# A change to a kernel

A Trainium2 kernel in raw Bass. Each change is traced through the code before it is run; then its result is given, and at the end why.

## The inputs

From the reference program:

~~~python
D_MODEL = 1024
BATCH = 1
SEQ = 1024
DEPTH = 2
GRID_W = 64
CTX_LEN = 256
CHUNK = 64
LN_EPS = 1e-5
GLA_WIDTH = D_MODEL // 2
GLA_HEADS = 4
GLA_DV = GLA_WIDTH // GLA_HEADS
GLA_DK = GLA_DV // 2
GLA_GATE_RANK = 16
GLA_GATE_NORM = 16.0
GLA_SIZES = (GLA_HEADS * GLA_DK, GLA_HEADS * GLA_DK, GLA_WIDTH, GLA_WIDTH, GLA_GATE_RANK, GLA_GATE_RANK)
GLA_COLS = sum(GLA_SIZES)
RWKV_WIDTH = D_MODEL // 2
RWKV_HEAD_DIM = 64
RWKV_HEADS = RWKV_WIDTH // RWKV_HEAD_DIM
RWKV_DECAY_RANK = 64
RWKV_ICLR_RANK = 64
RWKV_DECAY_SCALE = 0.6065306597
RWKV_GN_EPS = 64e-5
RWKV_SIZES = (RWKV_WIDTH, RWKV_WIDTH, RWKV_WIDTH, RWKV_WIDTH, RWKV_DECAY_RANK, RWKV_DECAY_RANK, RWKV_ICLR_RANK, RWKV_ICLR_RANK)
RWKV_COLS = sum(RWKV_SIZES)
EVEN_IN = GLA_COLS + RWKV_COLS
EVEN_OUT = GLA_WIDTH + RWKV_WIDTH
MLSTM_INNER = 2 * D_MODEL
MLSTM_HEADS = 4
MLSTM_DH = MLSTM_INNER // MLSTM_HEADS
QKV_BLOCK = 4
CONV_K = 3
kernel_name = 'hybrid_gla_rwkv7_mlstm_prefix_flow_block'
~~~

The reference program's inputs, by name, type and shape:

~~~text
x: float32 [1, 1024, 1024]
c: float32 [1, 1024]
ctx: float32 [1, 256, 1024]
c_ctx: float32 [1024]
mod_w: float32 [2, 1024, 3072]
mod_b: float32 [2, 3072]
ln_g: float32 [2, 1024]
ln_b: float32 [2, 1024]
e_w_in: float32 [1, 1024, 3872]
e_w_out: float32 [1, 1024, 1024]
gla_wa2_f: float32 [1, 16, 256]
gla_ba_f: float32 [1, 256]
gla_wa2_b: float32 [1, 16, 256]
gla_ba_b: float32 [1, 256]
gla_norm_g: float32 [1, 128]
rwkv_mu: float32 [1, 2304]
rwkv_w0_f: float32 [1, 512]
rwkv_ww2_f: float32 [1, 64, 512]
rwkv_w0_b: float32 [1, 512]
rwkv_ww2_b: float32 [1, 64, 512]
rwkv_a0_f: float32 [1, 512]
rwkv_wa2_f: float32 [1, 64, 512]
rwkv_a0_b: float32 [1, 512]
rwkv_wa2_b: float32 [1, 64, 512]
rwkv_k_k: float32 [1, 512]
rwkv_k_a: float32 [1, 512]
rwkv_r_k: float32 [1, 512]
rwkv_gn_g: float32 [1, 512]
rwkv_gn_b: float32 [1, 512]
o_w_in: float32 [1, 1024, 4096]
o_w_out: float32 [1, 2048, 1024]
ml_conv_w: float32 [1, 3, 3, 1, 2048]
ml_conv_b: float32 [1, 2048]
ml_wq: float32 [1, 512, 4, 4]
ml_wk: float32 [1, 512, 4, 4]
ml_wv: float32 [1, 512, 4, 4]
ml_wi_f: float32 [1, 6144, 4]
ml_bi_f: float32 [1, 4]
ml_wf_f: float32 [1, 6144, 4]
ml_bf_f: float32 [1, 4]
ml_wi_b: float32 [1, 6144, 4]
ml_bi_b: float32 [1, 4]
ml_wf_b: float32 [1, 6144, 4]
ml_bf_b: float32 [1, 4]
ml_norm_g: float32 [1, 2048]
ml_skip: float32 [1, 2048]
~~~

## The kernel

This version passes the check below. Parts that the changes do not touch are left out, as marked.

~~~python
from contextlib import ExitStack, contextmanager
import numpy as np
import concourse.bass as bass
from concourse import mybir
F32 = mybir.dt.float32
F32R = mybir.dt.float32r
I32 = mybir.dt.int32
ALU = mybir.AluOpType
ACT = mybir.ActivationFunctionType
P = 128
D = 1024
CTX = 256
SEQ = 1024
T = CTX + SEQ
# ... lines 15 to 17 left out
CH = 128
NCH = T // CH
CTXCH = CTX // CH
# ... lines 21 to 24 left out
HALF = DEC * CH / 2
# ... lines 26 to 34 left out
ORDER = [list(range(NCH)), list(range(CTXCH - 1, -1, -1)) + list(range(NCH - 1, CTXCH - 1, -1))]
LEVELS = [64, 32, 16, 8, 4, 2, 1]
FINE = [16, 8, 4, 2, 1]
def constants():
# ... lines 39 to 52 left out
    c["keep"] = np.broadcast_to((np.arange(T) % CH != 0).astype(one), (P, T))
# ... lines 54 to 92 left out
def after(names, name):
    return names.index(name) + 1
# ... lines 95 to 103 left out
TILE_PARAMS = 12
# ... lines 105 to 107 left out
def group_rows(g):
    return slice(32 * g, 32 * g + 32)
# ... lines 110 to 117 left out
        last = pe.transpose(G.PS[:, bank + i // 4, (i % 4) * P:(i % 4 + 1) * P], modrow[:, i * P:(i + 1) * P], G.c("ident"))
# ... lines 119 to 123 left out
def gate_matmul(pe, G, out, modrow, w, piece):
    g, at, n, _ = GATE_PIECES[piece]
    q = slice(32 * g, 32 * g + 2)
# ... lines 127 to 143 left out
        PS = G.PS
# ... lines 145 to 237 left out
    PS = G.PS
# ... lines 239 to 282 left out
def project_split(pe, PS, bank, wh, wl, hh, hl, pieces, at=0):
    for off, n in pieces:
        t = slice(at + off, at + off + n)
# ... lines 286 to 290 left out
def flat(PS, bank, rows=P, n=T):
# ... lines 292 to 331 left out
def count(tiles, n):
    return tiles.index(n) + 1
def values_phase(nc, A, G, hi, lo, free, win, w, wh, wl, wvh, wvl, wlr):
# ... lines 335 to 338 left out
    PS = G.PS
    sems = ("w_in0 w_in1 hi_ok lo_pool lr_ps lg_ok m_in0 m_in1 mod_k zeroed modb_in mod_row vec_ps vec_sb gate_ps gate_sb "
            "v_ps v_sb v_out0 v_out1 small step")
    with phase(nc, sems) as (block, s):
        w_in, m_in, v_out = [s["w_in0"], s["w_in1"]], [s["m_in0"], s["m_in1"]], [s["v_out0"], s["v_out1"]]
        def part(q):
            return slice(q * P, (q + 1) * P)
# ... lines 346 to 377 left out
        def _(pe):
# ... lines 379 to 390 left out
            for m in range(NCH):
                t = slice(m * CH, (m + 1) * CH)
# ... lines 393 to 450 left out
def project_phase(nc, A, G, xnat, hi, lo, LW, LA):
    win = A.p["e_w_in"][0].rearrange("(k p) n -> p k n", p=P)
    with ExitStack() as ctx:
# ... lines 454 to 474 left out
        more = sb("pair_bufs", [P, 6, T])
        bufs = [free[:, (2 + i) * T:(3 + i) * T] for i in range(6)] + [more[:, i] for i in range(6)]
# ... lines 477 to 481 left out
        PS = G.PS
        def col(p, j):
            return G.vc[:, p * NPAIR + j:p * NPAIR + j + 1]
# ... lines 485 to 487 left out
        def out(n):
            kind = TILES0[n][0]
            return {"wl": LW, "al": LA}[kind][:] if kind in ("wl", "al") else outs[:, STORED0.index(n) % OUTS0]
# ... lines 491 to 493 left out
        def pieces(i):
            off, m = PIECES[i]
            return slice(off, off + m), m
# ... lines 497 to 499 left out
        last = len(TILES0) - 1
        sems = ("w_in0 w_in1 hi_ok lo_ok prod evicted mixed posted stored0 stored1 step consts lr_in k_in r_in v_in "
                "pp_ps by_act by_dve sq_ok c_ok ln_ok root e_ok pl_ok ready0 ready1 rk_ok kh_ok st0 st1 st_pl st_bonus pstep half_ok")
        with phase(nc, sems) as (block, s):
# ... lines 504 to 512 left out
            def slot_free(eng, n):
                m = STORED0.index(n)
                if m >= OUTS0:
                    eng.wait_ge(stored[m % OUTS0], 16 * (m // OUTS0))
            def in_memory(eng, n):
                m = STORED0.index(n)
                eng.wait_ge(stored[m % OUTS0], 16 * (m // OUTS0 + 1))
            def piece_of(name, p, i):
                x = PREP_SEQ.index((name, p, i))
                return x, 6 + x % 2
            @block.sync
            def _(sp):
                def put(p, d, at, x):
                    at += P * d - S_AT
                    sp.dma_start(A.in_d[p].rearrange("c p n -> p c n")[:, :, at:at + P], x.rearrange("p (c t) -> p c t", t=CH)).then_inc(st[d], 16)
                def prep_io(n):
# ... lines 529 to 531 left out
                    if k == 0:
                        if p < 4:
                            if p:
                                sp.wait_ge(s["pp_ps"], PREP_SEQ.index(("a1", p - 1, 2)) + 1)
# ... lines 536 to 538 left out
                        if p:
# ... lines 540 to 544 left out
                            sp.wait_ge(s["by_dve"], BY_DVE.index(("bonus", p - 1, 2)) + 1)
# ... lines 546 to 560 left out
                for n in range(last + 1):
# ... lines 562 to 567 left out
                    if n - 1 in STORED0:
                        made(sp, n - 1)
                        sp.dma_start(dest(n - 1), out(n - 1)).then_inc(stored[STORED0.index(n - 1) % OUTS0], 16)
                made(sp, last)
                sp.dma_start(dest(last), out(last)).then_inc(stored[STORED0.index(last) % OUTS0], 16)
# ... lines 573 to 579 left out
            def _(pe):
                def prep_product(name, p):
                    for i in range(3):
                        x, bank = piece_of(name, p, i)
                        t, m = pieces(i)
                        if x >= 2:
                            before = PREP_SEQ[x - 2]
                            if before in BY_ACT:
                                pe.wait_ge(s["by_act"], BY_ACT.index(before) + 1)
                            else:
                                pe.wait_ge(s["by_dve"], BY_DVE.index(before) + 1)
                        if name[0] in "wa":
                            d = int(name[1])
                            q = slice(64 * d, 64 * d + 64)
# ... lines 594 to 621 left out
            def _(act):
# ... lines 623 to 632 left out
                def sigmoids(p, d):
                    if p:
                        act.wait_ge(st[d], 64 * p)
                    for name, dst, j in ((f"w{d}", sg[d], J_W0 + d), (f"a{d}", aa[d], J_A0 + d)):
                        for i in range(3):
# ... lines 638 to 640 left out
                            act.activation(dst[:, t], PS[:, bank, 0:m], ACT.Sigmoid, bias=col(p, j)).then_inc(s["by_act"], 1)
                def exponents(p):
# ... lines 643 to 645 left out
                    for d in range(2):
                        act.wait_ge(s["c_ok"], 2 * p + d + 1)
                        act.activation(kt[d], rt[d], ACT.Exp, scale=DEC, bias=half[:, 1:2])
                        ends = rt[d].rearrange("p (c t) -> p c t", t=CH)[:, :, (CH - 1) * (1 - d)]
# ... lines 650 to 653 left out
                def prep(n):
# ... lines 655 to 659 left out
                    if k == 2:
                        act.wait_ge(s["by_dve"], BY_DVE.index(("ksum", p, 2)) + 1)
# ... lines 662 to 665 left out
                for n in range(last + 1):
# ... lines 667 to 672 left out
                    if n in MIXED0:
                        m = MIXED0.index(n)
# ... lines 675 to 691 left out
            def _(dve):
# ... lines 693 to 707 left out
                def decay(p, d):
                    dve.wait_ge(s["by_act"], BY_ACT.index((f"a{d}", p, 2)) + 1)
                    if p:
                        dve.wait_ge(st[d], 64 * p)
                    for c in range(NCH):
                        t = slice(c * CH, c * CH + CH)
# ... lines 714 to 717 left out
                def prep(n):
# ... lines 719 to 728 left out
                    if k == 1:
# ... lines 730 to 733 left out
                        link(dve.tensor_scalar(kk, K, col(p, J_KK), None, ALU.mult))
# ... lines 735 to 745 left out
                    if k == 3:
                        dve.wait_ge(s["r_in"], 16 * (p + 1))
                        dve.wait_ge(s["e_ok"], 2 * p + 1)
                        link(dve.tensor_scalar(khs, aa[0], col(p, J_KA), ka1[:, p:p + 1], ALU.mult, ALU.add))
# ... lines 750 to 756 left out
                    if k == 4:
# ... lines 758 to 763 left out
                        link(dve.tensor_scalar(aa[1], aa[1], col(p, J_KA), ka1[:, p:p + 1], ALU.mult, ALU.add))
# ... lines 765 to 770 left out
                        dve.scalar_tensor_tensor(khs, R, col(p, J_RK), khs, ALU.mult, ALU.mult).then_inc(s["rk_ok"], 1)
                for n in range(last + 1):
# ... lines 773 to 775 left out
                    m = MIXED0.index(n)
                    kind, i, _ = TILES0[n]
                    row = {"wl": 0, "al": 1}[kind] if kind in ("wl", "al") else 2 + 4 * i + "rkvg".index(kind)
# ... lines 779 to 790 left out
LOWER, UPPER = slice(0, 64), slice(64, 128)
HALVED = [(LOWER, UPPER), (UPPER, LOWER)]
CHAIN = NCH - 1
def block32(k):
    return slice(32 * k, 32 * k + 32)
def rwkv_units(nc, A, G):
    with ExitStack() as ctx:
# ... lines 798 to 809 left out
        S = sb("S_rwkv", [P, 2, NCH, 64])
# ... lines 811 to 813 left out
        PS = G.PS
# ... lines 815 to 822 left out
        def slots(n):
            return slice(HC * (n % 2), HC * (n % 2) + HC)
# ... lines 825 to 828 left out
        def pieces(i):
            off, w = PIECES[i]
            return slice(off, off + w), w
        def out_bank(m):
            return 2 + 2 * (m % HC % 2)
        with phase(nc, sems) as (block, s):
            ld = [s[f"ld{c}"] for c in range(NCH)]
            @block.sync
            def _(sp):
                def load(m):
                    n, c = chunk(m)
                    sp.dma_start(C[:, c, S_AT:S_V], A.in_d[n // 2, c]).then_inc(ld[c], 16)
                    sp.dma_start(C[:, c, S_V:S_ALL], A.v0_d[n // 2][:, c * CH:c * CH + CH]).then_inc(ld[c], 16)
# ... lines 842 to 919 left out
            def _(pe):
                def scores(m, x, bank):
                    n, c = chunk(m)
                    for d in range(2):
                        for j, y in enumerate((S_AT, S_RT)):
                            for h in range(2):
                                q = slice(64 * h, 64 * h + 64)
# ... lines 927 to 1046 left out
                def out(m):
# ... lines 1048 to 1054 left out
                    heads = [slice(0, 64), slice(64, 128)]
# ... lines 1056 to 1073 left out
                def chain(p, i):
# ... lines 1075 to 1080 left out
                    for d in range(2):
                        c = ORDER[d][i]
                        for h in range(2):
                            q = slice(64 * h, 64 * h + 64)
                            last = pe.matmul(PS[q, 7, 64 * d:64 * d + 64], GT[q, c, d], S[q, d, c], start=True, stop=True)
                    last.then_inc(s["ch_ps"], 1)
                def readout(p, i):
                    if i == 0:
                        pe.wait_ge(s["ch_sb"], CHAIN * (p + 1))
                    else:
                        pe.wait_ge(s["rd_sb"], 3 * p + i)
                    for c in range(4 * i, min(4 * i + 4, NCH)):
                        for d in range(2):
                            for h in range(2):
                                q = slice(64 * h, 64 * h + 64)
                                last = pe.matmul(PS[q, 7, (c % 4) * P:(c % 4 + 1) * P], S[q, d, c], QT[q, c, d],
                                                 start=(d == 0), stop=(d == 1))
                    last.then_inc(s["rd_ps"], 1)
# ... lines 1099 to 1128 left out
                def use_stage(n):
# ... lines 1130 to 1133 left out
                    if p is not None:
                        readout(p, 0)
                    t64(n)
                    if p is not None:
                        readout(p, 1)
                    wu(HC * n)
                    if p is not None:
                        readout(p, 2)
# ... lines 1142 to 1161 left out
                for i in range(3):
                    readout(3, i)
# ... lines 1164 to 1168 left out
            def _(act):
# ... lines 1170 to 1195 left out
                def out(m):
# ... lines 1197 to 1200 left out
                    act.activation(Y[:, c * CH:c * CH + CH], PS[:, out_bank(m) + 1, 0:P], ACT.Copy).then_inc(s["out_act"], 1)
# ... lines 1202 to 1247 left out
            def _(pool):
# ... lines 1249 to 1253 left out
                pool.memset(S[:], 0.0).then_inc(s["zero"], 1)
# ... lines 1255 to 1270 left out
            def _(dve):
# ... lines 1272 to 1320 left out
                def chain(p, i):
                    dve.wait_ge(s["ch_ps"], CHAIN * p + i + 1)
                    for d in range(2):
                        c, c1 = ORDER[d][i], ORDER[d][i + 1]
                        last = dve.scalar_tensor_tensor(S[:, d, c1], PS[:, 7, 64 * d:64 * d + 64], PL[:, p, d, c:c + 1], HS[:, c, d],
                                                        ALU.mult, ALU.add)
                    last.then_inc(s["ch_sb"], 1)
                def readout(p, i):
                    t, w = pieces(i)
                    dve.wait_ge(s["rd_ps"], 3 * p + i + 1)
                    if i == 0:
                        dve.wait_ge(s["out_act"], NCH * (p + 1))
                        if p:
                            dve.wait_ge(s["st"], 16 * p)
                    dve.tensor_tensor(yc[:, t], PS[:, 7, 0:w], Y[:, t], ALU.add).then_inc(s["rd_sb"], 1)
# ... lines 1336 to 1361 left out
                def use_stage(n):
# ... lines 1363 to 1365 left out
                    if p is not None:
                        readout(p, 0)
                    t64(n)
                    if p is not None:
                        readout(p, 1)
                        readout(p, 2)
# ... lines 1372 to 1386 left out
                for i in range(3):
                    readout(3, i)
# ... lines 1389 to 1392 left out
GLA_HEADS = 4
NLEV = len(LEVELS)
NF = len(FINE)
GLA_GROUPS = [(0, 4), (4, 4), (8, 2)]
def gla_units(nc, A, G):
    with ExitStack() as ctx:
        def sb(n, s):
            return ctx.enter_context(nc.sbuf_tensor(n, s, F32))
        wa2, lg, ba = G.wa2, G.lg, G.vc[:, V_GBA:V_GBA + GLA_HEADS]
# ... lines 1402 to 1404 left out
        sG, V, VR = sb("gla_sG", [P, 2, T]), sb("gla_V", [P, 2, NCH, P]), sb("gla_VR", [P, NCH, P])
        AT, BL = sb("gla_A", [P, 2, 2, NCH, P]), sb("gla_blocks", [P, 2, 2, NCH, 32])
        KN, S = sb("gla_KN", [P, NCH, P]), sb("S_gla", [P, NCH, P])
        tot = sb("gla_tot", [P, NCH])
        x, l, kd, qd = sb("gla_x", [P, T]), sb("gla_l", [P, T]), sb("gla_kd", [P, T]), sb("gla_qd", [P, 2, 2, T])
# ... lines 1410 to 1412 left out
        PS = G.PS
        STEPS = GLA_HEADS * NLEV
        TURNED = [(0, CTX), (CTX, T)]
        sems = ("zero s_zero eps_ok lgr_ok st_in0 st_in1 nat_in gv_in0 gv_in1 x_ps x_sb gate_ok log_ok sum_ok turned qd_ex kd_ex qd_ok kd_ok base_ps base_sb "
                "kn_ps kn_sb vr_ps vr_sb dist expd x_ok scored far_sb near_sb merged blk_sb outer chain o_ps o_sb squared var_ps ln_ok root y_ok "
                "stored0 stored1 step act_step")
        def levels(h):
            return [(h * NLEV + lv, b) for lv, b in enumerate(LEVELS)]
# ... lines 1421 to 1432 left out
        def in_block(r):
            return slice(32 * r, 32 * r + 32)
        def rows(d):
            return slice(64 * d, 64 * d + 64)
        def at(d, n):
            return ORDER[d][n]
        with phase(nc, sems) as (block, s):
# ... lines 1440 to 1442 left out
            def _(sp):
# ... lines 1444 to 1447 left out
                    for d in range(2):
                        sp.dma_start(nat[rows(d), 0], A.gq_d[h // 2][rows(h % 2)]).then_inc(s["nat_in"], 16)
                    sp.dma_start(nat[rows(1), 1], A.gk_d[h // 2][rows(h % 2)]).then_inc(s["nat_in"], 16)
                def load_gv(h):
                    sp.dma_start(sG[:, h % 2], A.gg_d[h]).then_inc(gv_in[h % 2], 16)
                    sp.dma_start(V[:, h % 2], A.gv_d[:, :, P * h:P * (h + 1)]).then_inc(gv_in[h % 2], 16)
                load_nat(0)
                for h in range(2):
                    load_st(h)
                for h in range(2):
                    load_gv(h)
                for h in range(GLA_HEADS):
                    if h + 1 < GLA_HEADS:
                        sp.wait_ge(s["turned"], 4 * (h + 1))
                        sp.wait_ge(s["qd_ok"], h + 1)
                        load_nat(h + 1)
                    if h:
                        sp.wait_ge(s["y_ok"], h)
                        sp.dma_start(A.yT_d[h - 1], o[:, (h - 1) % 2]).then_inc(stored[(h - 1) % 2], 16)
                        if h + 1 < GLA_HEADS:
                            load_gv(h + 1)
                    if h + 2 < GLA_HEADS:
                        sp.wait_ge(s["x_ok"], NLEV * (h + 1))
                        sp.wait_ge(s["kd_ok"], h + 1)
                        sp.wait_ge(s["base_ps"], h + 1)
                        load_st(h + 2)
                h = GLA_HEADS - 1
                sp.wait_ge(s["y_ok"], h + 1)
                sp.dma_start(A.yT_d[h], o[:, h % 2]).then_inc(stored[h % 2], 16)
                for i in range(2):
                    sp.wait_ge(stored[i], 32)
            @block.tensor
            def _(pe):
# ... lines 1481 to 1486 stand in the diff
                        pe.matmul(PS[rows(0), prep_bank(i), 0:m], wa2[:, h, rows(0)], lg[:, off:off + m], start=True, stop=True)
                        if h == 0 and i == 0:
                            pe.wait_ge(s["lgr_ok"], 2)
                        pe.matmul(PS[rows(1), prep_bank(i), 0:m], wa2[:, h, rows(1)], lgr[:, off:off + m], start=True, stop=True).then_inc(s["x_ps"], 1)
                def base(h):
                    pe.wait_ge(st_in[h % 2], 32 * (h // 2 + 1))
                    pe.wait_ge(s["x_sb"], 3 * h + 3)
                    for c in range(NCH):
                        for r in range(4):
                            t = slice(c * CH + 32 * r, c * CH + 32 * r + 32)
                            last = pe.matmul(PS[in_block(r), prep_bank(1), 32 * c:32 * c + 32], k[rows(0), h % 2, t], q[rows(0), h % 2, t],
                                             start=True, stop=True)
                    last.then_inc(s["base_ps"], 1)
                def turn(h):
                    pe.wait_ge(s["kd_ok"], h + 1)
                    pe.wait_ge(s["base_sb"], h + 1)
                    if h:
                        pe.wait_ge(s["vr_sb"], 3 * h)
                    for j in range(3):
                        if j == 2:
                            pe.wait_ge(s["kn_sb"], 3 * h + 1)
                        for i, c in enumerate(chunks(j)):
                            last = pe.transpose(PS[:, prep_bank(j), i * P:(i + 1) * P], kd[:, c * CH:(c + 1) * CH], G.c("ident"))
                        last.then_inc(s["kn_ps"], 1)
                def flip(h):
                    pe.wait_ge(gv_in[h % 2], 32 * (h // 2 + 1))
                    pe.wait_ge(s["kn_sb"], 3 * h + 3)
                    if h + 1 < GLA_HEADS:
                        pe.wait_ge(s["base_sb"], h + 2)
                    for j in range(3):
                        if j == 2:
                            pe.wait_ge(s["vr_sb"], 3 * h + 1)
                        for i, n in enumerate(chunks(j)):
                            last = pe.matmul(PS[:, prep_bank(j), i * P:(i + 1) * P], G.c("flip"), V[:, h % 2, at(1, n)], start=True, stop=True)
                        last.then_inc(s["vr_ps"], 1)
                def far(n):
                    h = n // NLEV
                    pe.wait_ge(s["x_ok"], n + 1)
                    if h:
                        pe.wait_ge(s["far_sb"], h)
                        pe.wait_ge(s["merged"], fine(n))
                        pe.wait_ge(s["kn_sb"], 3 * h + 3)
                    else:
                        pe.wait_ge(s["base_sb"], 1)
                    for c in range(NCH):
                        for d in range(2):
                            out = PS[0:64, far_bank(d, c), 64 * (c % 8):64 * (c % 8) + 64]
                            last = pe.matmul(out, X[rows(d), n % 2, c * CH:c * CH + 64], X[rows(d), n % 2, c * CH + 64:c * CH + CH], start=True, stop=True)
                    last.then_inc(s["scored"], 1)
                def near(n):
                    h = n // NLEV
                    pe.wait_ge(s["x_ok"], n + 1)
                    pe.wait_ge(s["far_sb"], h + 1)
                    for c in range(NCH):
                        for u in range(2):
                            for d in range(2):
                                t = c * CH + 64 * u
                                last = pe.matmul(PS[in_block(2 * u), d, 32 * c:32 * c + 32], X[rows(d), n % 2, t:t + 32], X[rows(d), n % 2, t + 32:t + 64],
                                                 start=True, stop=True)
                    last.then_inc(s["scored"], 1)
                def scores(n):
                    h, lv = n // NLEV, n % NLEV
                    pe.wait_ge(s["x_ok"], n + 1)
                    if lv == 2:
                        pe.wait_ge(s["near_sb"], h + 1)
                    else:
                        pe.wait_ge(s["merged"], fine(n))
                    for c in range(NCH):
                        for r in range(4):
                            for d in range(2):
                                t = slice(c * CH + 32 * r, c * CH + 32 * r + 32)
                                last = pe.matmul(PS[in_block(r), d, 32 * c:32 * c + 32], X[rows(d), n % 2, t], X[rows(d), n % 2, t], start=True, stop=True)
                    last.then_inc(s["scored"], 1)
                def col(c):
                    return PS[:, 3 + c // 4, (c % 4) * P:(c % 4 + 1) * P]
                def outer(h):
                    pe.wait_ge(s["kn_sb"], 3 * h + 3)
                    pe.wait_ge(s["vr_sb"], 3 * h + 3)
                    if h:
                        pe.wait_ge(s["ln_ok"], h)
                    for n in range(NCH):
                        pe.matmul(col(n)[rows(0)], KN[:, n, rows(0)], V[:, h % 2, n], start=True, stop=True)
                        last = pe.matmul(col(n)[rows(1)], KN[:, n, rows(1)], VR[:, n], start=True, stop=True)
                    last.then_inc(s["outer"], 1)
                def readout(h):
                    if h == 0:
# ... lines 1573 to 1588 stand in the diff
                    for off, m in PIECES:
                        last = pe.matmul(PS[:, 3 + off // 512, 0:m], G.c("ones"), sq[:, off:off + m], start=True, stop=True)
                    last.then_inc(s["var_ps"], 1)
                gates(0)
                base(0)
# ... lines 1594 to 1612 stand in the diff
                            outer(h)
                        if lv == 6 and h + 1 < GLA_HEADS:
                            turn(h + 1)
                readout(GLA_HEADS - 1)
                variance(GLA_HEADS - 1)
            def placed(h, d, keys, queries):
                v = AT[keys, h % 2, d, :, queries] if d == 0 else AT[keys, h % 2, d, :, P - queries.stop:P - queries.start][:, :, ::-1]
                return v
            @block.scalar
            def _(act):
                step = Steps(act, s["act_step"])
                def gate_in(h):
                    if h:
                        act.wait_ge(s["sum_ok"], h)
                    for i, (off, m) in enumerate(PIECES):
                        act.wait_ge(s["x_ps"], 3 * h + i + 1)
                        act.activation(x[:, off:off + m], PS[:, prep_bank(i), 0:m], ACT.Identity, bias=ba[:, h:h + 1]).then_inc(s["x_sb"], 1)
                    act.wait_ge(s["x_sb"], 3 * h + 3)
                    step.link(act.activation(l[:], x[:], ACT.Abs))
                def log_gate(h):
                    step.link(act.activation(l[:], l[:], ACT.Exp, scale=-1.0))
                    act.activation(l[:], l[:], ACT.Ln, bias=G.c("ones")[:, 0:1]).then_inc(s["log_ok"], 1)
                def exponents(h):
                    act.wait_ge(s["sum_ok"], h + 1)
                    act.activation(kd[:], kd[:], ACT.Exp, scale=1.0 / 16).then_inc(s["kd_ex"], 1)
                    if h >= 2:
                        act.wait_ge(s["o_ps"], h - 1)
                    act.activation(qd[rows(0), h % 2, 0], b[rows(0), h % 2], ACT.Exp, scale=1.0 / 16).then_inc(s["qd_ex"], 1)
                    for lo, hi in TURNED:
                        act.activation(qd[rows(1), h % 2, 1, lo:hi], b[rows(1), h % 2, lo:hi][:, ::-1], ACT.Exp, scale=1.0 / 16).then_inc(s["qd_ex"], 1)
                def totals(h):
                    if h:
                        act.wait_ge(s["chain"], (NCH - 1) * h)
                    act.activation(tot[:], b[:, h % 2].rearrange("p (c t) -> p c t", t=CH)[:, :, CH - 1], ACT.Exp,
                                   scale=1.0 / 16).then_inc(s["qd_ex"], 1)
                def natural(h):
                    if h:
                        act.wait_ge(s["outer"], h)
                    for j in range(3):
                        c0, m = GLA_GROUPS[j]
                        act.wait_ge(s["kn_ps"], 3 * h + j + 1)
                        act.activation(KN[:, c0:c0 + m].rearrange("p c n -> p (c n)"), PS[:, prep_bank(j), 0:m * P], ACT.Copy).then_inc(s["kn_sb"], 1)
                def flipped(h):
                    if h:
                        act.wait_ge(s["o_ps"], h)
                    for j in range(3):
                        c0, m = GLA_GROUPS[j]
                        act.wait_ge(s["vr_ps"], 3 * h + j + 1)
                        act.activation(VR[:, c0:c0 + m].rearrange("p c n -> p (c n)"), PS[:, prep_bank(j), 0:m * P], ACT.Copy).then_inc(s["vr_sb"], 1)
# ... lines 1662 to 1665 left out
                def far(h):
# ... lines 1667 to 1671 left out
                    for d in range(2):
                        v = placed(h, d, slice(0, 64), slice(64, 128))
                        act.activation(v[:, 0:8], PS[0:64, d, :].rearrange("p (c t) -> p c t", t=64), ACT.Copy)
                        last = act.activation(v[:, 8:NCH], PS[0:64, far_bank(d, 8), 0:128].rearrange("p (c t) -> p c t", t=64), ACT.Copy)
                    last.then_inc(s["far_sb"], 1)
                def near(h):
                    act.wait_ge(s["scored"], NLEV * h + 2)
                    for d in range(2):
                        for u in range(2):
                            last = act.activation(placed(h, d, in_block(2 * u), in_block(2 * u + 1)),
                                                  PS[in_block(2 * u), d, 0:32 * NCH].rearrange("p (c t) -> p c t", t=32), ACT.Copy)
                    last.then_inc(s["near_sb"], 1)
                def evict(h):
                    act.wait_ge(s["o_ps"], h + 1)
                    if h >= 2:
                        act.wait_ge(stored[h % 2], 16 * (h // 2))
                    act.activation(o[:, h % 2], flat(PS, 3), ACT.Copy).then_inc(s["o_sb"], 1)
                    act.wait_ge(s["o_sb"], h + 1)
                    if h:
                        act.wait_ge(s["y_ok"], h)
                    act.activation(sq[:], o[:, h % 2], ACT.Square).then_inc(s["squared"], 1)
                def root(h):
                    act.wait_ge(s["var_ps"], h + 1)
                    act.activation(sq[:], flat(PS, 3), ACT.Ln, scale=1.0 / P, bias=eps[:]).then_inc(s["ln_ok"], 1)
                    act.wait_ge(s["ln_ok"], h + 1)
                    act.activation(sq[:], sq[:], ACT.Exp, scale=-0.5).then_inc(s["root"], 1)
                act.wait_ge(s["eps_ok"], 1)
                gate_in(0)
                log_gate(0)
                expd(0)
                exponents(0)
                totals(0)
                for h in range(GLA_HEADS):
                    for n, b_ in levels(h):
                        lv = n % NLEV
# ... lines 1707 to 1723 stand in the diff
                            if h:
                                root(h - 1)
                            flipped(h)
                        if lv == 5 and more:
                            exponents(h + 1)
                        if lv == 6 and more:
                            natural(h + 1)
                evict(GLA_HEADS - 1)
                root(GLA_HEADS - 1)
            @block.gpsimd
            def _(pool):
                def backward(h):
                    pool.wait_ge(s["nat_in"], 48 * (h + 1))
                    if h >= 2:
                        pool.wait_ge(s["x_ok"], NLEV * (h - 1))
                        pool.wait_ge(s["kd_ok"], h - 1)
                    if h == 1:
                        pool.wait_ge(s["zero"], 4)
                    elif h:
                        pool.wait_ge(s["blk_sb"], 8 * (h - 1))
                    for j, dst in enumerate((q, k)):
                        for i, (lo, hi) in enumerate(TURNED):
                            if h or j or i:
                                pool.wait_ge(s["turned"], 4 * h + 2 * j + i)
                            pool.tensor_copy(dst[rows(1), h % 2, lo:hi], nat[rows(1), j, lo:hi][:, ::-1]).then_inc(s["turned"], 1)
                def blocks(h):
                    pool.wait_ge(s["merged"], NF * (h + 1))
                    pool.wait_ge(s["turned"], 4 * min(h + 2, GLA_HEADS))
                    if h >= 2:
                        pool.wait_ge(s["o_ps"], h - 1)
                    for d in range(2):
                        for r in range(4):
                            if d or r:
# ... lines 1757 to 1760 left out
                pool.memset(AT[:, 0].rearrange("p d c t -> p (d c t)"), 0.0).then_inc(s["zero"], 1)
                pool.wait_ge(s["zero"], 1)
                pool.memset(AT[:, 1].rearrange("p d c t -> p (d c t)"), 0.0).then_inc(s["zero"], 1)
                pool.wait_ge(s["zero"], 2)
                pool.memset(qd[rows(1), :, 0], 0.0).then_inc(s["zero"], 1)
                pool.wait_ge(s["zero"], 3)
                pool.memset(qd[rows(0), :, 1], 0.0).then_inc(s["zero"], 1)
                for h in range(GLA_HEADS):
                    if h + 1 < GLA_HEADS:
# ... lines 1770 to 1772 left out
            def _(dve):
# ... lines 1774 to 1781 left out
                def to_end(h):
                    if h:
                        dve.wait_ge(s["kn_ps"], 3 * h)
                    b3 = b[:, h % 2].rearrange("p (c t) -> p c t", t=CH)
                    dve.tensor_tensor(kd[:].rearrange("p (c t) -> p c t", t=CH), b3[:, :, CH - 1:CH].broadcast_to([P, NCH, CH]), b3,
# ... lines 1787 to 1822 left out
                def decayed(h):
# ... lines 1824 to 1829 left out
                    for d in range(2):
                        last = dve.tensor_tensor(qd[rows(d), h % 2, d], qd[rows(d), h % 2, d], nat[rows(d), 0], ALU.mult)
                    last.then_inc(s["qd_ok"], 1)
                def states(h, first, end):
# ... lines 1834 to 1836 left out
                        if h:
                            dve.wait_ge(s["o_ps"], h)
                    for n in range(first, end):
                        if n:
                            dve.wait_ge(s["chain"], (NCH - 1) * h + n)
                        dve.scalar_tensor_tensor(S[:, n + 1], S[:, n], tot[:, n:n + 1], PS[:, 3 + n // 4, (n % 4) * P:(n % 4 + 1) * P],
                                                 ALU.mult, ALU.add).then_inc(s["chain"], 1)
                def finish(h):
                    dve.wait_ge(s["root"], h + 1)
                    step.link(dve.scalar_tensor_tensor(o[:, h % 2], o[:, h % 2], G.vc[:, V_GNG:V_GNG + 1], sq[:], ALU.mult, ALU.mult))
                    dve.wait_ge(gv_in[h % 2], 32 * (h // 2 + 1))
                    dve.tensor_tensor(o[:, h % 2], o[:, h % 2], sG[:, h % 2], ALU.mult).then_inc(s["y_ok"], 1)
                for lo, hi in TURNED:
                    dve.tensor_copy(lgr[:, lo:hi], lg[:, lo:hi][:, ::-1]).then_inc(s["lgr_ok"], 1)
                dve.memset(eps[:], EPS_LN).then_inc(s["eps_ok"], 1)
                dve.memset(S[:, 0], 0.0).then_inc(s["s_zero"], 1)
                log_sum(0)
                scan(0)
                dist(0)
                to_end(0)
                dist(1)
                diagonal(0)
                operands(0)
                decayed(0)
                for h in range(GLA_HEADS):
                    for n, b_ in levels(h):
                        lv = n % NLEV
                        more = h + 1 < GLA_HEADS
                        if n:
                            if n + 1 < STEPS:
                                dist(n + 1)
                            operands(n)
                        if n and (n - 1) % NLEV >= 2:
# ... lines 1870 to 1879 stand in the diff
                        if lv == 5 and h:
                            finish(h - 1)
                        if lv == 6:
                            if more:
                                decayed(h + 1)
                            states(h, 0, 5 if more else NCH - 1)
                merge(STEPS - 1)
                finish(GLA_HEADS - 1)
OUT_GROUPS = [(4, 4, 2), (4, 2, 2)]
YRING = 3
def out_phase(nc, A, G, layer, yT_d, w_out, n_k, tiles, x_of, xnew, store, extra=None):
    with ExitStack() as ctx:
        def sb(n, s, t=F32):
            return ctx.enter_context(nc.sbuf_tensor(f"{n}{layer}", s, t))
        w = sb("w_out", [P, 2, D])
        wh, wl = sb("w_out_hi", [P, n_k, D], F32R), sb("w_out_lo", [P, n_k, D], F32R)
        y = sb("y_in", [P, YRING, 4 * P])
        yh, yl = sb("y_in_hi", [P, YRING, 4 * P], F32R), sb("y_in_lo", [P, YRING, 4 * P], F32R)
        x = sb("x_res", [P, 3, D])
        n_gate = 2 if layer == 0 else 1
        gate, ln = sb("gate_row", [P, n_gate, D]), sb("ln_row", [P, 2, D])
        r = sb("resid", [P, 4, D])
        st = sb("stats", [P, 2, 2, 6])
        mv, rstd = sb("mean_var", [P, 2, 2]), sb("rstd", [P, 2, 2])
        eps = sb("eps_ln", [P, 1])
        PS = G.PS
        groups = OUT_GROUPS[layer]
        starts = [sum(groups[:g]) for g in range(len(groups))]
        sems = ("y_in0 y_in1 y_in2 w_in0 w_in1 wh_ok wl_ok yh_ok yl_ok yl_late row_in x_in0 x_in1 x_in2 used taken summed mean_ok root added "
                "stored0 stored1 step eps_ok extra_in")
        ring = 2 if layer else len(tiles)
        def late(g, k):
            n = k - 2
            return starts[g - 1] + n if g and 0 <= n < groups[g - 1] else None
        with phase(nc, sems) as (block, s):
# ... lines 1915 to 1927 left out
            def _(sp):
                def load_y(g, k):
# ... lines 1930 to 1933 left out
                    t = slice(starts[g] * P, (starts[g] + groups[g]) * P)
# ... lines 1935 to 1966 left out
            def _(pe):
                for g, m in enumerate(groups):
                    for k in range(n_k):
# ... lines 1970 to 1975 left out
                        for j in range(m):
# ... lines 1977 to 1979 left out
                            t = slice(j * P, j * P + P)
                            for h in range(2):
                                out, c = PS[:, 2 * (n % 4) + h, :], slice(512 * h, 512 * h + 512)
# ... lines 1983 to 2068 left out
def mlstm_inputs(nc, A, G, B):
    TILES = NT1
    with ExitStack() as ctx:
# ... lines 2072 to 2088 left out
        PS = G.PS
# ... lines 2090 to 2107 left out
        with phase(nc, sems) as (block, s):
# ... lines 2109 to 2131 left out
            def _(pe):
# ... lines 2133 to 2152 left out
                def z_part(t):
# ... lines 2154 to 2162 left out
                    for c in range(NCH):
                        last = pe.matmul(PS[:, 5 + c // 4, (c % 4) * P:(c % 4 + 1) * P], xm[:, i, c * CH:(c + 1) * CH], BD[:, i, 2],
# ... lines 2165 to 2245 left out
            def _(dve):
# ... lines 2247 to 2261 left out
                dve.memset(B.gates[:], 0.0)
# ... lines 2263 to 2267 left out
                for t in range(TILES):
# ... lines 2269 to 2273 left out
                    col = [cols[:, t, j:j + 1] for j in range(TILE_PARAMS)]
                    lat = acc[:, CTX:].rearrange("p (r w) -> p r w", w=GRID_W)
                    step.add(dve.tensor_scalar(lat, padl[:, 0:ROWS, 0:GRID_W], col[0], col[9], ALU.mult, ALU.add))
                    step.link(dve.tensor_scalar(acc[:, 0:CTX], padc[:, 0:CTX], col[3], col[9], ALU.mult, ALU.add))
                    for tap in range(1, 9):
                        a, b = tap // 3, tap % 3
                        if tap in (4, 5):
                            step.add(dve.scalar_tensor_tensor(acc[:, 0:CTX], padc[:, b:b + CTX], col[tap], acc[:, 0:CTX], ALU.mult, ALU.add))
                        ins = dve.scalar_tensor_tensor(lat, padl[:, a:a + ROWS, b:b + GRID_W], col[tap], lat, ALU.mult, ALU.add)
# ... lines 2283 to 2291 left out
                    dve.tensor_tensor(B.gates[:], PS[:, 5, 0:LRT], B.gates[:], ALU.add).then_inc(s["gate_sb"], 1)
# ... lines 2293 to 2296 left out
def mlstm_heads(nc, A, G, B):
# ... lines 2298 to 2303 left out
    with ExitStack() as ctx:
# ... lines 2305 to 2321 left out
        PS = G.PS
# ... lines 2323 to 2330 left out
        with phase(nc, sems) as (block, s):
            def gate_rows_in(eng, a, sem):
                for g in range(GROUPS4):
                    eng.dma_start(graw[32 * a:32 * a + 4, g * LRT:(g + 1) * LRT], B.gates[32 * g + 4 * a:32 * g + 4 * a + 4, :]).then_inc(sem, 16)
# ... lines 2335 to 2339 left out
            def _(sp):
                last = (TQ - 1) * P
                def load_k(h, g):
                    t = slice(groups[g][0] * CH, sum(groups[g]) * CH)
# ... lines 2344 to 2392 left out
            def _(pe):
                def gate_columns():
                    pe.wait_ge(s["rows_ok"], 1)
                    for bank in range(5):
                        for k in range(4):
                            src, c = (ga, gm)[(4 * bank + k) // NCH], (4 * bank + k) % NCH
                            last = pe.transpose(PS[:, TURN_BANKS[bank], k * P:(k + 1) * P], src[:, c * CH:(c + 1) * CH], G.c("ident"))
# ... lines 2400 to 2427 left out
                def values(n):
# ... lines 2429 to 2436 left out
                    for d in range(2):
                        seen = uses(d, i + CTXCH)
                        for j in seen:
                            wh, wl = (x[n % 2][:, slot(d, i + CTXCH, j)] for x in (WH, WL))
                            for half, q in enumerate((slice(0, 2 * P + 2), slice(2 * P + 2, 4 * P + 2))):
# ... lines 2442 to 2462 left out
            def _(act):
                gstep = Steps(act, s["gact_step"])
                def root(h, half):
                    act.wait_ge(s["mean_ok"], TQ * h + 4 * half + 4)
                    t = slice(4 * half, 4 * half + 4)
# ... lines 2468 to 2530 left out
            def _(dve):
                step = Steps(dve, s["step"])
                gstep = Steps(dve, s["gstep"])
                def gates():
                    dve.wait_ge(s["bias_in"], 64)
                    dve.wait_ge(s["rows_in"], 128)
                    dve.wait_ge(s["rows_in2"], 128)
                    gstep.publish(dve.tensor_scalar(gx, graw, bias[:], None, ALU.add), s["x_ok"], 1)
                    dve.wait_ge(s["l_ok"], 1)
                    gstep.link(dve.scalar_tensor_tensor(gl, gx, 0.0, gl, ALU.min, ALU.subtract))
                    for d in range(2):
                        r, f = slice(64 * d, 64 * d + 4), slice(64 * d + 32, 64 * d + 36)
                        def scan(out, in0, in1, first, op0, op1):
                            for lo, hi, prev in ((0, CTX, None), (CTX, T, CTX - 1 if d == 0 else 0)):
                                ini = first if prev is None else out[:, prev:prev + 1]
                                v = [z[:, lo:hi] if d == 0 else z[:, lo:hi][:, ::-1] for z in (out, in0, in1)]
                                gstep.link(dve.tensor_tensor_scan(v[0], v[1], v[2], ini, op0, op1))
                        gstep.link(dve.tensor_copy(gm[r], gl[f]))
                        scan(gF[r], unit[r], gm[r], 0.0, ALU.mult, ALU.add)
                        gstep.link(dve.tensor_tensor(ga[r], gx[r], gF[r], ALU.subtract))
                        scan(gM[r], ga[r], ga[r], -3e38, ALU.max, ALU.max)
                        gstep.link(dve.scalar_tensor_tensor(gm[r], gF[r], -1.0, gM[r], ALU.mult, ALU.subtract))
                    gstep.publish(dve.tensor_scalar(gM, gM, -1.0, None, ALU.mult), s["rows_ok"], 1)
# ... lines 2554 to 2565 left out
                def low_values(h):
                    for kt in range(4):
                        q = slice(VCOL[kt], VCOL[kt] + P)
# ... lines 2569 to 2633 left out
                def normalize(h, half):
                    t = slice(4 * half, 4 * half + 4)
# ... lines 2636 to 2640 left out
                def take(h, half):
                    t = slice(4 * P * half, 4 * P * (half + 1))
# ... lines 2643 to 2646 left out
                def finish(h, half):
                    t = slice(4 * P * half, 4 * P * (half + 1))
# ... lines 2649 to 2663 left out
                gates()
# ... lines 2665 to 2696 left out
def build(nc, inputs, out):
# ... lines 2698 to 2714 left out
    with ExitStack() as ctx:
# ... lines 2716 to 2719 left out
        G.PS = ctx.enter_context(nc.psum_tensor("PS", [P, 8, 512], F32))
# ... lines 2721 to 2733 left out
        B.gates = sb("gates1", [P, LRT])
        with ExitStack() as early:
# ... lines 2736 to 2742 left out
            G.wa2 = early.enter_context(nc.sbuf_tensor("wa2", [32, GLA_HEADS, P], F32))
# ... lines 2744 to 2746 left out
        with ExitStack() as c1:
            B.cols, B.wqkv, B.wg = (c1.enter_context(nc.sbuf_tensor(n, [P, NT1] + x, F32))
# ... lines 2749 to 2802 left out
~~~

## The check

Each version is built for the chip and then run in the instruction-level simulator with its race detector on. The run must end, and the outputs must be finite and agree with the reference within bounds. A version can fail by a data race, a semaphore race, a deadlock, NaN or inf, wrong values, a read of memory that it has not written, or a refusal by the build. The simulator fills memory that was never written with NaN and refuses most reads of bytes that still belong to an earlier tile.

## Change 1, to the kernel above

~~~diff
--- before.py
+++ after.py
@@ -1481,6 +1481,7 @@
                 def gates(h):
                     if h:
                         pe.wait_ge(s["kn_sb"], 3 * h)
+                        pe.wait_ge(s["far_sb"], h)
                     for i, (off, m) in enumerate(PIECES):
                         if i == 2:
                             pe.wait_ge(s["x_sb"], 3 * h + 1)
@@ -1573,16 +1574,18 @@
                         pe.wait_ge(s["zero"], 4)
                         pe.wait_ge(s["s_zero"], 1)
                     pe.wait_ge(s["chain"], (NCH - 1) * (h + 1))
+                    for c in range(NCH):
+                        n = ORDER[1].index(c)
+                        t = slice(c * CH, c * CH + CH)
+                        pe.matmul(col(c), S[:, c], qd[:, h % 2, 0, t], start=True, stop=False)
+                        pe.matmul(col(c), S[:, n], qd[:, h % 2, 1, t], start=False, stop=False)
                     pe.wait_ge(s["far_sb"], h + 1)
                     pe.wait_ge(s["near_sb"], h + 1)
                     pe.wait_ge(s["blk_sb"], 8 * (h + 1))
                     for c in range(NCH):
                         n = ORDER[1].index(c)
-                        t = slice(c * CH, c * CH + CH)
-                        pe.matmul(col(c), V[:, h % 2, c], AT[:, h % 2, 0, c], start=True, stop=False)
-                        pe.matmul(col(c), VR[:, n], AT[:, h % 2, 1, n], start=False, stop=False)
-                        pe.matmul(col(c), S[:, c], qd[:, h % 2, 0, t], start=False, stop=False)
-                        last = pe.matmul(col(c), S[:, n], qd[:, h % 2, 1, t], start=False, stop=True)
+                        pe.matmul(col(c), V[:, h % 2, c], AT[:, h % 2, 0, c], start=False, stop=False)
+                        last = pe.matmul(col(c), VR[:, n], AT[:, h % 2, 1, n], start=False, stop=True)
                     last.then_inc(s["o_ps"], 1)
                 def variance(h):
                     pe.wait_ge(s["squared"], h + 1)
@@ -1594,19 +1597,17 @@
                 for h in range(GLA_HEADS):
                     for n, b in levels(h):
                         lv = n % NLEV
+                        if lv == 1 and h + 1 < GLA_HEADS:
+                            gates(h + 1)
                         (far, near, scores)[min(lv, 2)](n)
-                        if h == 0 and lv == 1:
+                        if h == 0 and lv == 0:
                             turn(0)
-                        if lv == 1:
-                            if h + 1 < GLA_HEADS:
-                                gates(h + 1)
-                            if h:
-                                readout(h - 1)
-                        if lv == 3:
-                            if h:
-                                variance(h - 1)
-                            if h + 1 < GLA_HEADS:
-                                base(h + 1)
+                        if lv == 1 and h:
+                            readout(h - 1)
+                        if lv == 2 and h + 1 < GLA_HEADS:
+                            base(h + 1)
+                        if lv == 3 and h:
+                            variance(h - 1)
                         if lv == 4:
                             flip(h)
                         if lv == 5:
@@ -1707,17 +1708,18 @@
                         more = h + 1 < GLA_HEADS
                         if n + 1 < STEPS:
                             expd(n + 1)
-                        if h == 0 and lv == 1:
-                            natural(0)
                         if lv == 0:
                             far(h)
+                            if h == 0:
+                                natural(0)
                         if lv == 1:
                             if more:
                                 gate_in(h + 1)
+                            near(h)
+                            if more:
                                 log_gate(h + 1)
                             if h:
                                 totals(h)
-                            near(h)
                         if lv == 2 and h:
                             evict(h - 1)
                         if lv == 4:
@@ -1870,10 +1872,9 @@
                             merge(n - 1)
                         if lv == 0 and h:
                             states(h - 1, 5, NCH - 1)
-                        if lv == 2 and more:
+                        if lv == 3 and more:
                             log_sum(h + 1)
                             scan(h + 1)
-                        if lv == 3 and more:
                             diagonal(h + 1)
                         if lv == 4 and more:
                             to_end(h + 1)
~~~

### Trace

1. The hunks in diff order.
- PE `gates(h)` gains `pe.wait_ge(s["far_sb"], h)`. It writes `prep_bank(i)`.
- PE `readout(h)` splits one loop into two. The S/qd products come first with `start=True`. The V/AT and VR/AT products follow after the `far_sb`, `near_sb` and `blk_sb` waits with `start=False`. The banks are 3, 4, 5 through `col(c)`.
- PE main loop: `gates(h+1)` moves ahead of `near`, `turn(0)` moves from lv 1 to lv 0, and `base(h+1)` moves from lv 3 to lv 2. `readout` stays at lv 1 and `variance` at lv 3.
- ACT: `natural(0)` moves to lv 0 behind `far(0)`, and `near(h)` moves between `gate_in` and `log_gate`.
- DVE: `log_sum` and `scan` move from lv 2 to lv 3, in front of `diagonal`.

2. Gates wait. For h+1=1 the call needs `kn_sb` >= 3 and `far_sb` >= 1; for 3 it needs 9 and 3. PE has already issued `far(7h)` at lv 0 and ACT evicts it at lv 0, so the count arrives. Formerly `near` stood in front of `gates` and brought `far_sb` >= h+1 with it. The new wait replaces that ordering, so this move closes.

3. Could the first trip deadlock?
- PE: `far(0)` increments `scored` to 1. `turn(0)` posts `kn_ps` 1 and 2, then waits `kn_sb` >= 1 for j=2.
- ACT: `expd(1)`, `far(0)`, then `natural(0)`, which takes `kn_ps` 1 and posts `kn_sb` 1. PE resumes and `kn_sb` reaches 3.
- PE `gates(1)` posts `x_ps` 4 and 5 and waits `x_sb` >= 4, which ACT `gate_in(1)` gives at lv 1 before `near(0)` waits on `scored` 2. PE then issues `near(1)`.

No cycle shows in the printed lines. The wait inside `expd` is left out.

4. `turn(0)` now directly follows `far(0)`. Its waits are:
`pe.wait_ge(s["kd_ok"], h + 1)` and `pe.wait_ge(s["base_sb"], h + 1)`, both for 1, and `vr_sb` is skipped at h=0. Neither counter is incremented by ACT `far`. Before the change, `near(1)` on PE had waited `far_sb` >= 1 first. That cover went with the move, and unlike `gates`, `turn` received no substitute.

5. Do the banks meet? `prep_bank` and `far_bank` are defined in omitted lines, so the banks must be inferred.
- ACT `far` reads `PS[0:64, d, :]` for chunks 0-7, plus `PS[0:64, far_bank(d, 8), 0:128]` for chunks 8 and 9. Both directions use columns 0:128 there, so they need two banks apart from banks 0 and 1.
- Banks 3, 4, 5 hold `outer(h-1)`, of which `states(h-1, 5, NCH-1)` still reads 4 and 5 around lv 0. PE `far` has no wait on `chain`.
- That leaves 2, 6, 7. The prep banks are two as well: j=2 waits for j=0's eviction while j=0 and j=1 run freely.
- Two from three and two from three must share one.

PE `far` itself confirms it: it waits `base_sb` >= 1 at h=0 and `kn_sb` >= 3h+3 later, which are the evictions of prep-bank contents. The wait just added to `gates`, another prep-bank writer, fits too. A far bank reached only through bank 3 would leave those waits without a purpose.

6. Is there another order between ACT's far read and `turn(0)`? `base_sb` 1 is already required by `far(0)`. `kd_ok` 1 is not advanced by the far eviction: DVE issues `decayed(0)` before its loop. `natural(0)` follows `far(0)` on ACT, but that orders the reader of `kn_ps`, not the transpose that produces it. Only j=2 is protected, by `kn_sb` >= 1. For j=0 and j=1 PE writes whole 128-partition tiles, columns from 0 up to 512, with nothing ordering them after ACT's read of partitions 0:64, columns 0:128. PE writes in issue order behind its own far matmuls, while ACT must still copy chunks 0-7 of d=0 before the first chunk 8-9 copy. The transposes can destroy `far(0)` scores for chunks 8 and 9. The Trainium skill's PSUM page also says that a TensorE write and a ScalarE read in one bank and quadrant at once collide in hardware. The suspicion stands: an unordered write against a read.

7. Later trips of `turn`: `turn(h+1)` is at lv 6, after `near` waited `far_sb` >= h+1. Only the h=0 call is exposed.

8. Readout accumulation. `col(c)` is bank 3 + c//4, so chunks 0-3 share bank 3, 4-7 bank 4, and 8-9 bank 5. Each tile is 128 columns on all partitions. First loop: c=0 with `start=True` writes columns 0:128 and its second product adds. c=1 with `start=True` then clears the written bits of the whole 2 KiB bank, c=0's included; c=2 and c=3 do likewise. By the PSUM page, the first matmul of a group clears the bits over the bank in the written quadrants, and a later one without it overwrites where the bit is clear.
In the second loop, c=0's V/AT product with `start=False` finds clear bits and overwrites S·qd; VR/AT then adds to that. The inter-chunk part is lost for chunks 0, 1, 2, 4, 5, 6 and 8. Chunks 3, 7 and 9 survive. The old loop finished all four products of one chunk before the next start, so it never met this. It is a second fault, of wrong finite values, first met in `readout(0)` during head 1.

9. Readout inputs moved ahead of waits: S needs `chain` >= 9(h+1), which stays ahead. The zero halves of qd are covered by `zero` >= 4. The AT reads stay behind `far_sb`, `near_sb` and `blk_sb`. These close.

10. `base(h+1)` at lv 2 waits `x_sb` >= 3h+6, so all three gate pieces are evicted before `prep_bank(1)` is overwritten. `diagonal(h+1)` at lv 3 reads it and `flip` waits `base_sb` >= h+2. This closes.

11. ACT `near(h)` after `gate_in`: it reads banks 0 and 1, and `scores` at lv 2 waits `near_sb` >= h+1. DVE `log_sum` and `scan` at lv 3 still precede `to_end` at lv 4, and `exponents(h+1)` waits `sum_ok` >= h+2 at lv 5. Both close as far as printed.

12. Weighing: two faults. The readout bits give wrong values on every schedule, but only at head 1 and only visible in the compared output. `turn(0)` against ACT `far(0)` arises in head 0, before any readout, and the race detector should report the missing order during the run. Its bank overlap is inferred by count and by the waits rather than printed. Forecast: fails first as a data race in PSUM, with wrong values as the alternative.

Verdict before the run: it fails with a data race (chance of passing: 2 in 100).

### Result

The version failed with a data race.

~~~text
PsumBankConflict: PSUM bank conflict (core 0): Activation READ(PS) and the earlier PE WRITE(PS) both use PSUM bank 7, partitions 0-31, and nothing orders them: the earlier instruction is PE instruction #6123 and engine Activation is only synchronized with PE instructions through #6115.
Prior Instruction I-11897 :  PE Matmult out=[dt.float32@PS_set+3968:[[4096, 128], [1, 128]]] in=[dt.float32@cst_set:[[900, 128], [1, 128]], dt.float32@gla_kd_set+896:[[1280, 128], [1, 128]]] start_tensor_calc=True stop_tensor_calc=True is_transpose=True tile_size=(128, 128) tile_position=(0, 0)  update:S[kn_ps]++1
Current Instruction I-14346 : ACT Activation out=[dt.float32@gla_A_set+2367:[[5120, 64], [128, 2], [-1, 64]]] in=[dt.float32@PS_set+3584:[[4096, 64], [1, 128]], 0, 1, 0] func=ActivationFunctionType.Copy  update:S[far_sb]++1
~~~

## Trying a fix

Steps 4 to 6 found it: I-11897, the `turn(0)` transpose of chunk 7 from `kd`, writes bank 7 unordered with `far(0)`'s copy of columns 0:128, I-14346. `turn` must wait for `far_sb`. Step 8's cleared bits also need repair: one `start=True` per readout bank.

~~~diff
--- before.py
+++ after.py
@@ -1502,4 +1502,5 @@
                     pe.wait_ge(s["kd_ok"], h + 1)
                     pe.wait_ge(s["base_sb"], h + 1)
+                    pe.wait_ge(s["far_sb"], max(h, 1))
                     if h:
                         pe.wait_ge(s["vr_sb"], 3 * h)
@@ -1578,5 +1579,5 @@
                         n = ORDER[1].index(c)
                         t = slice(c * CH, c * CH + CH)
-                        pe.matmul(col(c), S[:, c], qd[:, h % 2, 0, t], start=True, stop=False)
+                        pe.matmul(col(c), S[:, c], qd[:, h % 2, 0, t], start=(c % 4 == 0), stop=False)
                         pe.matmul(col(c), S[:, n], qd[:, h % 2, 1, t], start=False, stop=False)
                     pe.wait_ge(s["far_sb"], h + 1)
~~~

ACT reaches `far(0)` before `natural(0)`, so the new wait needs nothing from `turn(0)`; later calls find their count reached. In the readout, chunks 0, 4 and 8 clear banks 3, 4 and 5 once, other chunks first overwrite their clear columns, and the second loop adds. The old contents are consumed before `chain` allows this. Remaining risks are the left-out waits in `expd`, `log_sum` and `diagonal`, but no printed count is short. Chance of passing: 88 in 100.

The patched version stopped with an error in the simulator.

~~~text
RuntimeError: I-12559: start=False matmul into PS outside an open accumulation group in that PSUM bank (none started, already stopped, or the data belongs to another group): missing start=True?
~~~

### A second try, on top of the first

The data race is gone; the first readout patch fell short. A PE count forward from `turn(0)`'s chunk 7 transpose, waits included, likely puts I-12559 at the third product of `readout(0)`'s second loop: chunk 1's V/AT. The first loop opened one group per bank, and its later chunks passed with `start=False`. Then chunk 0's VR/AT product, `start=False, stop=True`, closed bank 3's group while chunks 1 to 3 still had products to add, which is the message's "already stopped". The fault is the per-chunk stop beside a per-bank start. With the split loops and one start per bank kept, a repair is to stop each bank's group only at its last chunk: 3, 7 and 9, for banks 3, 4 and 5. More starts would clear the bits again.

~~~diff
--- before.py
+++ after.py
@@ -1587,5 +1587,5 @@
                         n = ORDER[1].index(c)
                         pe.matmul(col(c), V[:, h % 2, c], AT[:, h % 2, 0, c], start=False, stop=False)
-                        last = pe.matmul(col(c), VR[:, n], AT[:, h % 2, 1, n], start=False, stop=True)
+                        last = pe.matmul(col(c), VR[:, n], AT[:, h % 2, 1, n], start=False, stop=(c % 4 == 3 or c == NCH - 1))
                     last.then_inc(s["o_ps"], 1)
                 def variance(h):
~~~

Each bank now has one start, at chunks 0, 4 and 8, and one stop, at chunks 3, 7 and 9, with all its products between them. `o_ps` is still posted after chunk 9, so ACT evicts only closed groups. `outer` and `variance` open and close their own. No wait changes. What remains is a later fault behind the left-out waits, as moved work in heads 1 to 3 had not fully run. Chance of passing: 90 in 100.

The patched version passed the check.

The pass confirms that the race is gone and that one start and one stop per bank satisfy the simulator; the patched version was not run on a chip. "already stopped" is one of three reasons in the message; the place rests on a count through PE lines that are all printed, taking one number for each wait and each product, and the pass fits it. The patch cures both faults. Later `turn` calls gain no order; `turn(0)` gives up its overlap with ACT's `far(0)` copy.

## Why change 1 failed

Two engines must not touch one PSUM bank and quadrant at once; the simulator's message and the Trainium skill's PSUM page give this rule. Before the change, `near(1)`'s wait for `far_sb` protected `turn(0)`. On a chip, an overlap raises `PSUM_COLLISION` with mostly wrong reads, and even without overlap the transpose of chunk 4, the first of its group, can overwrite columns 0:128 before ACT reads them.

The readout has its own rule: each `start=True` clears the bank's written bits in the quadrants that it writes, so chunks sharing a bank in split loops may have at most one start, on the bank's first product. The simulator also wants the group open until its last product. By the same page the stop flag has no observable effect on the chip, so there the changed `start`, not the changed `stop`, keeps the sums.

The trace in hindsight. Steps 4 and 6 decided the first fault, and step 8 the second.

Step 5 inferred the shared bank because `prep_bank` and `far_bank` are left out; the message settles it as bank 7, direction 1. Step 6 also rests on unprinted `kd_ok` increments, and step 3 leaves `expd` open.

Step 8's lost S·qd parts follow from the code and the PSUM page, but no run showed those wrong values: the failing run stopped earlier, and the first try already had one start per bank. That try kept a stop per chunk, which the simulator refused. Step 12 is therefore wrong that the readout fault shows only in the compared output: change 1 has the same stop on chunk 0 before chunk 1's `start=False` product, so the simulator would have stopped there at the latest, before any output was compared. The patched version keeps the split readout and the other moves of the change.

To carry over. When a block of any engine's program is moved ahead of another, list the waits the block inherited from what stood in front of it, and check each PSUM bank it touches against the other engines' pending reads and writes. When accumulation groups in one bank are split into two loops, trace the written bits across every `start=True`, and, for the simulator, leave the stop for the bank's last product.
